# A change to a kernel

A Trainium2 kernel in Tile for eight cores. Each change is traced through the code before it is run; then its result is given, and at the end why.

## The inputs

From the reference program:

~~~python
D_MODEL = 1024
BATCH = 1
SEQ = 2048
DEPTH = 1
D_MIX = D_MODEL
D_RG = D_MIX // 2
D_ML = D_MIX - D_RG
RG_BLOCKS = 8
RG_BLOCK_DIM = D_RG // RG_BLOCKS
RG_C = 8.0
ML_HEADS = 4
ML_HEAD_DIM = D_ML // ML_HEADS
ML_CHUNK = 64
CONV_WIDTH = 4
D_FF = 4 * D_MODEL
EPS = 1e-6
SPLIT_SIZES = (D_RG, D_RG, D_ML, D_ML, D_ML, D_ML, ML_HEADS, ML_HEADS)
D_IN = sum(SPLIT_SIZES)
kernel_name = "hymba_rglru_mlstm_sandwich_layer"
_drawn_inputs = setup_float32
def setup_float32(seed: int = 0) -> dict:
    key = jax.random.key(0)
    ks = jax.random.split(key, 24)
    f32 = jnp.float32
    nrm = lambda k, shape, scale: jax.random.normal(k, shape, f32) * scale
    gain = lambda k, shape: 1.0 + 0.02 * jax.random.normal(k, shape, f32)
    u = jax.random.uniform(ks[9], (DEPTH, D_RG), f32, 0.9, 0.999)
    p = u ** (1.0 / RG_C)
    rg_lambda = jnp.log(p) - jnp.log1p(-p)
    ml_fgate_b = jnp.linspace(3.0, 6.0, ML_HEADS, dtype=f32)[None, :] + nrm(ks[13], (DEPTH, ML_HEADS), 0.1)
    return {
        "x": jax.random.normal(ks[0], (BATCH, SEQ, D_MODEL), f32),
        "pre_mix_gain": gain(ks[1], (DEPTH, D_MODEL)),
        "w_in": nrm(ks[2], (DEPTH, D_MODEL, D_IN), D_MODEL ** -0.5),
        "rg_conv_w": nrm(ks[3], (DEPTH, CONV_WIDTH, D_RG), CONV_WIDTH ** -0.5),
        "rg_conv_b": nrm(ks[4], (DEPTH, D_RG), 0.02),
        "rg_gate_r_w": nrm(ks[5], (DEPTH, RG_BLOCKS, RG_BLOCK_DIM, RG_BLOCK_DIM), RG_BLOCK_DIM ** -0.5),
        "rg_gate_r_b": nrm(ks[6], (DEPTH, D_RG), 0.02),
        "rg_gate_i_w": nrm(ks[7], (DEPTH, RG_BLOCKS, RG_BLOCK_DIM, RG_BLOCK_DIM), RG_BLOCK_DIM ** -0.5),
        "rg_gate_i_b": nrm(ks[8], (DEPTH, D_RG), 0.02),
        "rg_lambda": rg_lambda,
        "ml_conv_w": nrm(ks[10], (DEPTH, CONV_WIDTH, 2 * D_ML), CONV_WIDTH ** -0.5),
        "ml_conv_b": nrm(ks[11], (DEPTH, 2 * D_ML), 0.02),
        "ml_igate_b": nrm(ks[12], (DEPTH, ML_HEADS), 0.1),
        "ml_fgate_b": ml_fgate_b,
        "rg_out_gain": gain(ks[14], (DEPTH, D_RG)),
        "ml_out_gain": gain(ks[15], (DEPTH, D_ML)),
        "w_out": nrm(ks[16], (DEPTH, D_MIX, D_MODEL), D_MIX ** -0.5),
        "post_mix_gain": gain(ks[17], (DEPTH, D_MODEL)),
        "pre_mlp_gain": gain(ks[18], (DEPTH, D_MODEL)),
        "mlp_w_up": nrm(ks[19], (DEPTH, D_MODEL, D_FF), D_MODEL ** -0.5),
        "mlp_w_down": nrm(ks[20], (DEPTH, D_FF, D_MODEL), D_FF ** -0.5),
        "post_mlp_gain": gain(ks[21], (DEPTH, D_MODEL)),
    }
def setup_float32(seed=0):
    import zlib
    import numpy as np
    out = dict(_drawn_inputs(seed))
    spreads = {}
    factors = {'rg_gate_r_b': 8.0,
     'rg_gate_i_b': 8.0,
     'ml_conv_b': 6.159,
     'ml_igate_b': 200.0,
     'rg_out_gain': 94.843,
     'ml_out_gain': 83.651,
     'post_mix_gain': 10.297,
     'pre_mlp_gain': 41.835,
     'post_mlp_gain': 55.589}
    for name, (base, spread) in spreads.items():
        noise = np.random.default_rng([zlib.crc32(name.encode()), seed]).standard_normal(out[name].shape)
        drawn = base * np.exp(spread * noise) if base else spread * noise
        out[name] = __import__('jax').numpy.asarray(drawn.astype(out[name].dtype))
    for name, factor in factors.items():
        out[name] = (out[name] * factor).astype(out[name].dtype)
    return out
def setup_inputs():
    return {k: jnp.asarray(v).astype(jnp.bfloat16) for k, v in setup_float32(0).items()}
~~~

## The kernel

This version passes the check below. Parts that the changes do not touch are left out, as marked.

~~~python
from contextlib import ExitStack
import concourse.tile as tile
import concourse.bass as bass
from concourse import mybir
from concourse.replica_groups import get_cc_xor_peer_info
F32 = mybir.dt.float32
BF = mybir.dt.bfloat16
AF = mybir.ActivationFunctionType
OP = mybir.AluOpType
AX = mybir.AxisListType
NCORE = 8
T = 256
D = 1024
KT = 8
HALO = 3
TH = T + HALO
GROUP = [list(range(8))]
BIG = 1.0e30
LN_EPS = 1e-6
NW = 10
def input_shard_spec():
    return {}
def kernel(tc, ins, outs):
# ... lines 24 to 36 left out
    ):
        mx_guard = ExitStack()
        mx = mx_guard.enter_context(tc.sbuf_pool(name="mx", bufs=1))
        def pj(shape=(128, 512), dtype=F32, name="pj"):
            return ps.tile(list(shape), dtype, name=name, tag="pj", bufs=6)
        def tp(shape, dtype, name="tp"):
            return ps.tile(list(shape), dtype, name=name, tag="tp", bufs=2)
        def after(inst, *earlier):
            for e in earlier:
                tc.add_manual_dep(
                    inst.ins, e.ins.name,
                    mybir.DependencyInfo(mybir.DependencyClass.Sync, mybir.DependencyReason.DATA),
                    reason="paced load")
        V, S, G_, PE = nc.vector, nc.scalar, nc.gpsimd, nc.tensor
        h1 = apool.tile([128, 2, D], BF, name="h1")
        warm = h1[:, 0, 0:512]
        V.memset(warm, 0.0)
        sce = mx.tile([4, 8, 2], F32, name="sce")
        call = mx.tile([128, 8, 516], BF, name="call")
        ste = mx.tile([8, 8, 128], F32, name="ste")
# ... lines 57 to 60 left out
        def gather(dst, src, sem):
            return cc.remote_dma_broadcast_einops(dst, src, remote_sem=sem, repeat="R p f -> S p R f")
        xt = apool.tile([128, 2, D], BF, name="xt")
        xh = apool.tile([24, 128], BF, name="xh")
# ... lines 65 to 71 left out
        w_up = ins["mlp_w_up"][0].rearrange("(k p) f -> p k f", p=128)
        w_dn = ins["mlp_w_down"][0].rearrange("(k p) d -> p k d", p=128)
        loads = []
        def load8(name, src, k, *deps):
            t = wpool.tile([128, 4096], BF, name=name, tag="w8k", bufs=NW)
            v = t[:].rearrange("p (k e) -> p k e", k=k)
            d = nc.sync.dma_start(out=v, in_=src)
            after(d, *loads[-2:-1], *deps)
            loads.append(d)
            return v
        def load_win(name, c0):
            return load8(name, w_in[:, :, c0:c0 + 512], KT)
        gbc = {}
        for nm in ("pre_mix_gain", "post_mix_gain", "pre_mlp_gain", "post_mlp_gain"):
            gbc[nm] = cpool.tile([128, D], BF, name="g_" + nm)
        mog = cpool.tile([128, 512], BF, name="mog")
        S.dma_start(out=gbc["pre_mix_gain"][:], in_=ins["pre_mix_gain"][0:1, :].to_broadcast([128, D]))
        wif8 = wpool.tile([128, KT, 8], BF, name="wif8")
        nc.sync.dma_start(out=wif8[:], in_=w_in[:, :, 3072:3080])
        w_rx = load_win("w_rx", 0)
        prm = [cpool.tile([64, 128], BF, name="prm0"), cpool.tile([32, 128], BF, name="prm1")]
        V.memset(prm[0][:], 0.0)
        V.memset(prm[1][:], 0.0)
        gw = cpool.tile([128, 4, 2, 128], BF, name="gw")
# ... lines 96 to 98 left out
        def prow(key, src, eng, part):
            n = src.shape[0]
            r = fill[part]
            eng.dma_start(out=prm[part][r:r + n, :], in_=src)
            rows[key] = r + 64 * part
            fill[part] += n
        prow("rcw", ins["rg_conv_w"][0].rearrange("w (t c) -> (w t) c", c=128), S, 0)
        prow("mcw", ins["ml_conv_w"][0].rearrange("w (t c) -> (w t) c", c=128), S, 0)
        eps0 = cpool.tile([128, 1], F32, name="eps0")
        V.memset(eps0[:], 1.0)
        tch = cpool.tile([128, 1], F32, name="tch")
        S.activation(tch[:], eps0[:], AF.Sqrt)
        prow("mcb", ins["ml_conv_b"][0].rearrange("(t c) -> t c", c=128), S, 1)
        prow("lam", ins["rg_lambda"][0].rearrange("(t c) -> t c", c=128), S, 1)
        ident = cpool.tile([128, 128], BF, name="ident")
        G_.memset(ident[:], 0.0)
        G_.affine_select(out=ident[:], in_=ident[:], pattern=[[-1, 128]], compare_op=OP.not_equal,
                         fill=1.0, base=0, channel_multiplier=1)
        blk = cpool.tile([24, 3, 8], F32, name="blk")
        G_.memset(blk[:], 1.0)
        G_.affine_select(out=blk[:], in_=blk[:], pattern=[[-8, 3], [0, 8]], compare_op=OP.is_ge,
                         fill=0.0, base=0, channel_multiplier=1)
        G_.affine_select(out=blk[:], in_=blk[:], pattern=[[8, 3], [0, 8]], compare_op=OP.is_ge,
                         fill=0.0, base=7, channel_multiplier=-1)
        prow("gain", ins["pre_mix_gain"][0].rearrange("(k c) -> k c", c=128), G_, 0)
        prow("rcb", ins["rg_conv_b"][0].rearrange("(t c) -> t c", c=128), G_, 0)
        ifb_b = cpool.tile([36, 1], BF, name="ifb_b")
        G_.dma_start(out=ifb_b[32:36, :], in_=ins["ml_fgate_b"][0].rearrange("(h o) -> h o", o=1))
        prow("rbr", ins["rg_gate_r_b"][0].rearrange("(t c) -> t c", c=128), G_, 1)
        prow("rbi", ins["rg_gate_i_b"][0].rearrange("(t c) -> t c", c=128), G_, 1)
        gwd = []
        for gi, nm in enumerate(("rg_gate_r_w", "rg_gate_i_w")):
            src = ins[nm][0].rearrange("(t two) i j -> two i t j", two=2)
            for half in range(2):
                gwd.append(G_.dma_start(
                    out=gw[half * 64:(half + 1) * 64, :, gi, half * 64:(half + 1) * 64], in_=src[half]))
        prow("rog", ins["rg_out_gain"][0].rearrange("(t c) -> t c", c=128), G_, 1)
        G_.dma_start(out=ifb_b[0:4, :], in_=ins["ml_igate_b"][0].rearrange("(h o) -> h o", o=1))
        w_k = load8("w_k", w_in[:, :, 1536:2048], KT, gwd[3])
        w_v = load_win("w_v", 2048)
        w_q = load_win("w_q", 1024)
        w_rg = load_win("w_rg", 512)
        w_o = load_win("w_o", 2560)
        tab = cpool.tile([128, 16], F32, name="tab")
        V.memset(tab[:, 0:8], 1.0)
        V.memset(tab[:, 8:16], 0.0)
        pm = cpool.tile([128, 8], F32, name="pm")
        V.tensor_copy(pm[:], tab[:, bass.ds(8 - pid_dve, 8)])
        mhalf = cpool.tile([128, 4], F32, name="mhalf")
        V.memset(mhalf[:], -0.5)
        epsd = cpool.tile([128, 1], F32, name="epsd")
        V.memset(epsd[:], LN_EPS)
        onepe = cpool.tile([128, 1], F32, name="onepe")
        V.memset(onepe[:], 0.25 * (1.0 + 2.0 ** -23))
        wif = wpool.tile([128, KT, 36], BF, name="wif")
        V.memset(wif[:], 0.0)
        junk = apool.tile([128, D], BF, name="junk")
        pwm = pj((128, 512), F32, "pwm")
        def heat(n):
            for i in range(n):
                PE.matmul(pwm[:], lhsT=h1[:, 0, 0:128], rhs=warm, start=True, stop=True)
        heat(10)
        def rstd_of(ss, n, name):
            p, f = ss.shape
            t = wk.tile([p, f], F32, name=name + "_l")
            S.activation(t[:], ss, AF.Sqrt, bias=epsd[:p, :], scale=1.0 / n)
            o = wk.tile([p, f], F32, name=name)
            V.reciprocal(o[:], t[:])
            return o
        uT = mx.tile([128, KT, TH], BF, name="uT")
        cp = cpool.tile([128, 96], F32, name="cp")
        cpb = cpool.tile([128, 64], BF, name="cpb")
        pp0 = tp((128, 64), BF, "pp0")
        PE.transpose(pp0[:], prm[0][:], ident[:64, :64])
        def P(key, i):
            c = rows[key] + i
            return cp[:, c:c + 1]
        def P4(key, n=4):
            return cp[:, rows[key]:rows[key] + n]
        ssqs, ssh = [wk.tile([128, 1], F32, name="ssq") for b in range(2)], wk.tile([24, 1], F32, name="ssh")
        rsl = [wk.tile([128, 1], F32, name="rsl") for b in range(2)]
        rshl = wk.tile([24, 1], F32, name="rshl")
        psh = pj((24, 1), F32, "psh")
        xgs = [wk.tile([128, D], BF, name="xg", tag="xg") for b in range(2)]
        pts = [tp((128, KT, 128), BF, "pt") for b in range(2)]
        sl = [slice(HALO + b * 128, HALO + (b + 1) * 128) for b in range(2)]
        def x_sq(b):
            S.activation(junk[:], xt[:, b, :], AF.Square, accum_out=ssqs[b][:])
            S.activation(rsl[b][:], ssqs[b][:], AF.Sqrt, bias=epsd[:], scale=1.0 / D)
        def x_gain(b):
            V.tensor_tensor(xgs[b][:], xt[:, b, :], gbc["pre_mix_gain"][:], OP.mult)
        def x_scale(b):
            V.reciprocal(rsl[b][:], rsl[b][:])
            V.tensor_scalar(xgs[b][:], xgs[b][:], rsl[b][:], None, OP.mult)
            for k in range(KT):
                PE.transpose(pts[b][:, k, :], xgs[b][:, k * 128:(k + 1) * 128], ident[:])
# ... lines 195 to 215 left out
        xgh = wk.tile([24, 128], BF, name="xgh")
# ... lines 217 to 219 left out
        ifb = cpool.tile([36, 1], F32, name="ifb")
        nfb = cpool.tile([36, 1], F32, name="nfb")
        V.tensor_scalar(nfb[32:36, :], ifb_b[32:36, :], -1.0, None, OP.mult)
        def dgt(tag, name):
            return mx.tile([128, 16, 128], BF, name=name, tag=tag, bufs=1)
        def diag(eng, out, col0, nt, lo, hi):
            wv = cpb[:, col0:col0 + 4 * nt].rearrange("p (w t) -> p t w", w=4)
            for t in range(lo, hi):
                eng.tensor_tensor(out[:, 4 * (t % 4):4 * (t % 4) + 4, :], ident[:].unsqueeze(1).to_broadcast([128, 4, 128]),
                                  wv[:, t, :].unsqueeze(2).to_broadcast([128, 4, 128]), OP.mult)
# ... lines 230 to 232 left out
        nbr = cpool.tile([128, 4], F32, name="nbr")
        nbi = cpool.tile([128, 4], F32, name="nbi")
        hcb = cpool.tile([128, 8], F32, name="hcb")
        n8 = cpool.tile([128, 4], F32, name="n8")
        n8x = cpool.tile([128, 4], F32, name="n8x")
        def params_b():
# ... lines 239 to 243 left out
            ll = wk.tile([128, 4], F32, name="ll")
# ... lines 245 to 257 left out
        identf = cpool.tile([128, 128], F32, name="identf")
        G_.tensor_copy(identf[:], ident[:])
        sp = mx.tile([4, T], F32, name="sp")
        S.activation(sp[:], pif[32:36, :], AF.Softplus, bias=nfb[32:36, :], scale=-1.0)
        bigm = cpool.tile([128, 128], BF, name="bigm")
        G_.memset(bigm[:], 0.0)
        G_.affine_select(out=bigm[:], in_=bigm[:], pattern=[[1, 128]], compare_op=OP.is_ge,
                         fill=BIG, base=0, channel_multiplier=-1)
        dm = cpool.tile([4, 4, 9], F32, name="dm")
        G_.memset(dm[:], 0.0)
        G_.affine_select(out=dm[:], in_=dm[:], pattern=[[-1, 4], [0, 9]], compare_op=OP.not_equal,
                         fill=1.0, base=0, channel_multiplier=1)
        ones4 = cpool.tile([4, 128], F32, name="ones4")
        G_.memset(ones4[:], 1.0)
        vau = mx.tile([128, 2, 4, 129], BF, name="vau")
        G_.memset(vau[:, :, :, 128:129], 1.0)
        sel = cpool.tile([68, 4, 128], BF, name="sel")
# ... lines 275 to 278 left out
        G3 = mx.tile([68, T], BF, name="G3")
        G_.memset(G3[:], 0.0)
        onesb = cpool.tile([128, 128], BF, name="onesb")
        G_.memset(onesb[:], 1.0)
        diag(G_, dgk, rows["mcw"], 8, 4, 8)
        Fn = mx.tile([4, T], F32, name="Fn")
        gg = mx.tile([4, T], F32, name="gg")
        Gl = mx.tile([4, T], F32, name="Gl")
        sc = mx.tile([4, 2], F32, name="sc")
        ngm = mx.tile([4, 1], F32, name="ngm")
        kwr = sp
        def gates_a():
            V.tensor_tensor_scan(Fn[:], sp[:], sp[:], 0.0, OP.add, OP.max)
            V.scalar_tensor_tensor(gg[:], pif[0:4, :], ifb[0:4, :], Fn[:], OP.add, OP.add)
        def gates_b():
            V.tensor_tensor_scan(Gl[:], gg[:], gg[:], -3.0e38, OP.max, OP.max)
            V.tensor_scalar(sc[:, 0:1], Fn[:, T - 1:T], -1.0, None, OP.mult)
            scd = V.tensor_copy(sc[:, 1:2], Gl[:, T - 1:T])
            V.tensor_scalar(ngm[:], sc[:, 1:2], -1.0, None, OP.mult)
            inc = gather(sce[:], sc[:], s0)
            cc.wait_inc(s0, inc, acquire=[sce[:]])
            return scd
        def mm_ch(w, t, name="pc"):
            p = pj((128, TH), F32, name)
            for k in range(KT):
                PE.matmul(p[:], lhsT=w[:, k, t * 128:(t + 1) * 128], rhs=uT[:, k, :],
                          start=(k == 0), stop=(k == KT - 1))
            return p
        def evac(p, eng):
            u = wk.tile([128, TH], BF, name="cu", bufs=3)
            if eng is S:
                S.copy(u[:], p[:])
            else:
                eng.tensor_copy(u[:], p[:])
            return u
        def dconv(u, t, dg):
            y = pj((128, T), F32, "py")
            for w_ in range(4):
                PE.matmul(y[:], lhsT=dg[:, 4 * t + w_, :], rhs=u[:, w_:w_ + T], start=(w_ == 0), stop=(w_ == 3))
            return y
        kT = mx.tile([128, 4, T], BF, name="kT")
        qT = mx.tile([128, 4, T], BF, name="qT")
        st = mx.tile([128, 4, 2], F32, name="st")
        aa = mx.tile([128, 4, T], F32, name="aa")
        ix = mx.tile([128, 4, T], F32, name="ix")
        a2 = mx.tile([128, 4, T], F32, name="a2")
        rsum = mx.tile([128, 4], F32, name="rsum")
        def rg_post(t, y):
            xc = wk.tile([128, T], BF, name="xc", tag="t512", bufs=4)
            S.activation(xc[:], y[:], AF.Identity, bias=P("rcb", t))
            return xc
        def rg_gate_mm(t, xc):
            p = pj((128, 2, T), F32, "pg")
            for g in range(2):
                PE.matmul(p[:, g, :], lhsT=gw[:, t, g, :], rhs=xc[:], start=True, stop=True)
            return p
        def rg_gate_post(t, p, xc):
            er = wk.tile([128, T], F32, name="er", tag="t1k", bufs=4)
            S.activation(er[:], p[:, 0, :], AF.Tanh, bias=nbr[:, t:t + 1], scale=0.5, accum_out=rsum[:, t:t + 1])
            ei = wk.tile([128, T], F32, name="ei", tag="t1k", bufs=4)
            S.activation(ei[:], p[:, 1, :], AF.Tanh, bias=nbi[:, t:t + 1], scale=0.5)
            S.activation(aa[:, t, :], er[:], AF.Exp, bias=n8[:, t:t + 1], scale=n8[:, t:t + 1])
            G_.tensor_tensor(a2[:, t, :], aa[:, t, :], aa[:, t, :], OP.mult)
            V.scalar_tensor_tensor(ix[:, t, :], ei[:], 1.0, xc[:], OP.add, OP.mult)
        def rg_sqrt(t2):
            s2_ = slice(2 * t2, 2 * t2 + 2)
            S.activation(a2[:, s2_, :], a2[:, s2_, :], AF.Sqrt, bias=onepe[:], scale=-0.25)
            for t in range(2 * t2, 2 * t2 + 2):
                G_.tensor_tensor(ix[:, t, :], ix[:, t, :], a2[:, t, :], OP.mult)
        def rg_scan(t2):
            for t in range(2 * t2, 2 * t2 + 2):
                V.tensor_tensor_scan(a2[:, t, :], aa[:, t, :], ix[:, t, :], 0.0, OP.mult, OP.add)
        def qk_conv(u, t, dg, b0):
            y = pj((128, T), F32, "py")
            for w_ in range(4):
                PE.matmul(y[:], lhsT=dg[:, 4 * t + w_, :], rhs=u[:, w_:w_ + T], start=(w_ == 0), stop=(w_ == 3))
            return y, hcb[:, b0 + t:b0 + t + 1]
        def silu(dst, t, y):
            py, bias = y
            yb = wk.tile([128, T], BF, name="yb", tag="t512", bufs=4)
            S.activation(yb[:], py[:], AF.Identity, bias=bias)
            e = wk.tile([128, T], F32, name="e", tag="t1k", bufs=4)
            S.activation(e[:], yb[:], AF.Tanh)
            V.scalar_tensor_tensor(dst[:, t, :], e[:], 1.0, yb[:], OP.add, OP.mult)
# ... lines 363 to 369 left out
        p2 = mm_ch(w_rx, 2)
        u2 = evac(p2, V)
        gates_a()
        y1 = dconv(u1, 1, dgr)
# ... lines 374 to 387 left out
        x3 = rg_post(3, y3)
        g2 = rg_gate_mm(2, x2)
        rg_gate_post(2, g2, x2)
        S.activation(kwr[:], gg[:], AF.Exp, bias=ngm[:])
        pk1 = mm_ch(w_k, 1)
        uk1 = evac(pk1, V)
# ... lines 394 to 398 left out
        V.tensor_tensor(rsum[:], rsum[:], n8[:], OP.mult)
        V.tensor_tensor(rsum[:], rsum[:], n8x[:], OP.add)
        S.activation(st[:, :, 0], rsum[:], AF.Exp)
        pk2 = mm_ch(w_k, 2)
        uk2 = evac(pk2, V)
        yk1 = qk_conv(uk1, 1, dgk, 4)
        silu(kT, 1, yk1)
        ptk = tp((128, 4, 4), F32, "ptk")
        for b in range(2):
            PE.transpose(ptk[:, b, :], kwr[:, b * 128:(b + 1) * 128], identf[:4, :4])
            PE.transpose(ptk[:, 2 + b, :], gg[:, b * 128:(b + 1) * 128], identf[:4, :4])
        gt = mx.tile([128, 4, 4], F32, name="gt")
        V.tensor_copy(gt[:], ptk[:])
        def gtok(b, h):
            return gt[:, 2 + b, h:h + 1]
        Fm = mx.tile([4, 8], F32, name="Fm")
        V.tensor_tensor(Fm[:], sce[:, :, 0], pm[:4, :], OP.mult)
        cum = mx.tile([4, 8], F32, name="cum")
        V.tensor_tensor_scan(cum[:], ones4[:, :8], Fm[:], 0.0, OP.mult, OP.add)
        pk3 = mm_ch(w_k, 3)
        uk3 = evac(pk3, V)
        yk2 = qk_conv(uk2, 2, dgk, 4)
        silu(kT, 2, yk2)
        Dm = mx.tile([4, 8], F32, name="Dm")
        V.tensor_tensor(Dm[:], Fm[:], cum[:], OP.subtract)
        V.tensor_scalar(Dm[:], Dm[:], cum[:, 7:8], None, OP.add)
        tm = mx.tile([4, 8], F32, name="tm")
        V.tensor_tensor(tm[:], Dm[:], sce[:, :, 1], OP.add)
        mb = mx.tile([4, 8], F32, name="mb")
        V.tensor_scalar(mb[:], pm[:4, :], -1.0, BIG, OP.add, OP.mult)
        V.tensor_tensor(tm[:], tm[:], mb[:], OP.add)
        wr = mx.tile([4, 9], F32, name="wr")
        mi = wr[:, 8:9]
        mx8 = mx.tile([4, 1], F32, name="mx8")
        V.tensor_reduce(mx8[:], tm[:], AX.X, OP.max)
        V.tensor_tensor(mi, mx8[:], cum[:, 7:8], OP.max)
        nmi = mx.tile([4, 1], F32, name="nmi")
        V.tensor_scalar(nmi[:], mi, -1.0, None, OP.mult)
        G = mx.tile([4, T], F32, name="G")
        gr = mx.tile([4, T], F32, name="gr")
        V.tensor_scalar(G[:], Gl[:], mi, None, OP.max)
        def mm_tok(w, b):
            p = pj()
            for k in range(KT):
                PE.matmul(p[:], lhsT=uT[:, k, HALO + b * 128:HALO + (b + 1) * 128], rhs=w[:, k, :],
                          start=(k == 0), stop=(k == KT - 1))
            return p
        qs = mx.tile([128, 4, T], BF, name="qs")
        SP = [mx.tile([128, 384], BF, name="SP%d" % h) for h in range(4)]
        def att_g(h):
            pG = pj((128, T), F32, "pG")
            PE.matmul(pG[:], lhsT=sel[:, h, :], rhs=G3[:], start=True, stop=True)
            return pG
        def att_s(h):
            pS = pj((128, 384), F32, "pS")
            PE.matmul(pS[:, 0:T], lhsT=kT[:, h, 0:128], rhs=qT[:, h, :], start=True, stop=True)
            PE.matmul(pS[:, T:384], lhsT=kT[:, h, 128:T], rhs=qT[:, h, 128:T], start=True, stop=True)
            return pS
        def att_p(h, pG):
            w1 = wk.tile([128, T], BF, name="w1", tag="t512", bufs=4)
            arg = wk.tile([128, 384], F32, name="arg")
            ar3 = arg[:].rearrange("p (a s) -> p a s", a=3)[:, 0:3:2, :]
            V.scalar_tensor_tensor(arg[:, 0:128], pG[:, 0:128], gtok(0, h), bigm[:], OP.subtract, OP.add)
            V.scalar_tensor_tensor(arg[:, 256:384], pG[:, 128:256], gtok(1, h), bigm[:], OP.subtract, OP.add)
            S.activation(w1[:], pG[:], AF.Exp, bias=wB[:, h, 8:9], scale=-1.0)
            S.activation(arg[:, 128:256], pG[:, 128:256], AF.Exp, bias=gtok(0, h), scale=-1.0)
            S.activation(ar3, ar3, AF.Exp, scale=-1.0)
            return w1, arg
        def att_f(h, pS, w1, arg):
            V.tensor_tensor(SP[h][:], pS[:], arg[:], OP.mult)
            G_.tensor_tensor(qs[:, h, :], qT[:, h, :], w1[:], OP.mult)
        gel = mx.tile([128, 4, T], BF, name="gel")
        so = mx.tile([128, 2, 512], BF, name="so")
        def gate_mm(t2):
            p = pj((128, 2, T), F32, "pgt")
            for i in range(2):
                t = 2 * t2 + i
                for k in range(KT):
                    PE.matmul(p[:, i, :], lhsT=w_rg[:, k, t * 128:(t + 1) * 128], rhs=uT[:, k, HALO:],
                              start=(k == 0), stop=(k == KT - 1))
            return p
        def dg_c(h):
            G_.tensor_tensor(dgC[h // 2][:, (h % 2) * 8:(h % 2) * 8 + 8, :],
                             ident[:].unsqueeze(1).to_broadcast([128, 8, 128]),
                             wB[:, h, 0:8].unsqueeze(2).to_broadcast([128, 8, 128]), OP.mult)
        def o_gate(b):
            po = mm_tok(w_o, b)
            S.activation(so[:, b, :], po[:], AF.Tanh, scale=0.5)
            G_.tensor_scalar(so[:, b, :], so[:, b, :], 0.5, 0.5, OP.mult, OP.add)
# ... lines 488 to 490 left out
        S.activation(wr[:, 0:8], tm[:], AF.Exp, bias=nmi[:])
        S.copy(vau[:, 0, :, 0:128], pv0[:].rearrange("p (h e) -> p h e", h=4))
        pv1 = mm_tok(w_v, 1)
        S.copy(vau[:, 1, :, 0:128], pv1[:].rearrange("p (h e) -> p h e", h=4))
        wx = mx.tile([4, 4, 9], F32, name="wx")
        V.tensor_tensor(wx[:], dm[:], wr[:].unsqueeze(1).to_broadcast([4, 4, 9]), OP.mult)
        rg_sqrt(0)
        rg_sqrt(1)
        kw = mx.tile([128, 2, 4, 128], BF, name="kw")
        for b in range(2):
            pt = tp((128, 4, 128), BF, "ptkk")
            for h in range(4):
                PE.transpose(pt[:, h, :], kT[:, h, b * 128:(b + 1) * 128], ident[:])
            V.tensor_tensor(kw[:, b, :, :], pt[:], gt[:, b, :].unsqueeze(2).to_broadcast([128, 4, 128]), OP.mult)
        pq0 = mm_ch(w_q, 0)
        uq0 = evac(pq0, V)
# ... lines 507 to 509 left out
        V.tensor_tensor(G3[64:68, :], gr[:], G3[32:36, :], OP.subtract)
        pw = tp((128, 36), F32, "pw")
        PE.matmul(pw[:], lhsT=ones4[:], rhs=wx[:].rearrange("p a b -> p (a b)"), start=True, stop=True)
        cloc = mx.tile([128, 4, 129], BF, name="cloc")
        for hp in range(2):
            p = pj((128, 2, 129), F32, "pcl")
            for i in range(2):
                h = hp * 2 + i
                for b in range(2):
                    PE.matmul(p[:, i, :], lhsT=kw[:, b, h, :], rhs=vau[:, b, h, :],
                              start=(b == 0), stop=(b == 1))
            sent = V.tensor_copy(cloc[:, 2 * hp:2 * hp + 2, :], p[:])
        inc = gather(call[:], cloc[:].rearrange("p h e -> p (h e)"), s1)
        cc.wait_inc(s1, inc, acquire=[call[:]])
        wB = mx.tile([128, 4, 9], F32, name="wB")
        V.tensor_copy(wB[:], pw[:].rearrange("p (a b) -> p a b", a=4))
        dgC = [dgt("dg0", "dgC0"), dgt("dg1", "dgC1")]
        wo = [load8("wo%d" % n, w_out[:, :, n * 512:(n + 1) * 512], KT, scd) for n in range(2)]
        for nm in ("post_mix_gain", "pre_mlp_gain", "post_mlp_gain"):
            nc.sync.dma_start(out=gbc[nm][:], in_=ins[nm][0:1, :].to_broadcast([128, D]))
        nc.sync.dma_start(out=mog[:], in_=ins["ml_out_gain"][0:1, :].to_broadcast([128, 512]))
        wup = [load8("wup%d" % j, w_up[:, :, j * 512:(j + 1) * 512], KT) for j in range(2)]
        pq1 = mm_ch(w_q, 1)
        uq1 = evac(pq1, V)
        yq0 = qk_conv(uq0, 0, dgq, 0)
# ... lines 535 to 537 left out
        rg_scan(0)
        dg_c(0)
        pq2 = mm_ch(w_q, 2)
        uq2 = evac(pq2, V)
        yq1 = qk_conv(uq1, 1, dgq, 0)
        pG1 = att_g(1)
        silu(qT, 1, yq1)
        pg0 = gate_mm(0)
        pS0 = att_s(0)
        att_f(0, pS0, *f0)
        f1 = att_p(1, pG1)
        rg_scan(1)
        V.tensor_copy(st[:, :, 1], a2[:, :, T - 1])
        dg_c(1)
        pq3 = mm_ch(w_q, 3)
        uq3 = evac(pq3, V)
        yq2 = qk_conv(uq2, 2, dgq, 0)
        pG2 = att_g(2)
        silu(qT, 2, yq2)
        pst = tp((8, 128), F32, "pst")
        PE.transpose(pst[:], st[:].rearrange("p t s -> p (t s)"), identf[:])
        stt = mx.tile([8, 128], F32, name="stt")
        V.tensor_copy(stt[:], pst[:])
        inc = gather(ste[:], stt[:], s2)
        cc.wait_inc(s2, inc, acquire=[ste[:]])
        pS1 = att_s(1)
        att_f(1, pS1, *f1)
        f2_ = att_p(2, pG2)
        dg_c(2)
        o_gate(0)
        yq3 = qk_conv(uq3, 3, dgq, 0)
        pG3 = att_g(3)
        silu(qT, 3, yq3)
        pS2 = att_s(2)
        att_f(2, pS2, *f2_)
        f3 = att_p(3, pG3)
        dg_c(3)
        ms = Gl
        V.tensor_tensor(ms[:], Fn[:], G[:], OP.subtract)
        fl = Gl
        S.activation(fl[:], ms[:], AF.Exp)
        pg1 = gate_mm(1)
        pS3 = att_s(3)
        att_f(3, pS3, *f3)
        S.activation(gel[:, 0:2, :], pg0[:], AF.Gelu_apprx_tanh)
        S.activation(gel[:, 2:4, :], pg1[:], AF.Gelu_apprx_tanh)
        pfl = tp((128, 2, 4), F32, "pfl")
        for b in range(2):
            PE.transpose(pfl[:, b, :], fl[:, b * 128:(b + 1) * 128], identf[:4, :4])
        flt = mx.tile([128, 2, 4], F32, name="flt")
        V.tensor_scalar(flt[:], pfl[:], float(128 ** 0.5), None, OP.mult)
        psr = tp((128, 8, 8), F32, "psr")
        for c in range(8):
            PE.transpose(psr[:, c, :], ste[:, c, :], identf[:8, :8])
        am = mx.tile([128, 4, 8], F32, name="am")
        hm_ = mx.tile([128, 4, 8], F32, name="hm_")
        psv = psr[:].rearrange("p c (t s) -> p t c s", s=2)
        pmb = pm[:].unsqueeze(1).to_broadcast([128, 4, 8])
        V.tensor_scalar(am[:], psv[:, :, :, 0], -1.0, None, OP.add)
        V.tensor_tensor(hm_[:], psv[:, :, :, 1], pmb, OP.mult)
        V.tensor_tensor(am[:], am[:], pmb, OP.mult)
        V.tensor_scalar(am[:], am[:], 1.0, None, OP.add)
        V.memset(am[:, :, 0:1], 0.0)
        hs = mx.tile([128, 32], F32, name="hs")
        V.tensor_tensor_scan(hs[:], am[:].rearrange("p t c -> p (t c)"), hm_[:].rearrange("p t c -> p (t c)"),
                             0.0, OP.mult, OP.add)
        cin = mx.tile([128, 4, 129], BF, name="cin")
        for hp in range(2):
            p = pj((128, 2, 129), F32, "pci")
            for i in range(2):
                h = hp * 2 + i
                for c in range(8):
                    PE.matmul(p[:, i, :], lhsT=dgC[h // 2][:, (h % 2) * 8 + c, :],
                              rhs=call[:, c, h * 129:(h + 1) * 129], start=(c == 0), stop=(c == 7))
            S.copy(cin[:, 2 * hp:2 * hp + 2, :], p[:])
        yT = apool.tile([128, 8, T], BF, name="yT")
        yg = kw[:].rearrange("p b h e -> p (b h e)").rearrange("p (t s) -> p t s", t=4)
        sqs = []
        for t in range(4):
            V.tensor_tensor_scan(a2[:, t, :], aa[:, t, :], ix[:, t, :], hs[:, t * 8 + 7:t * 8 + 8], OP.mult, OP.add)
            V.tensor_tensor(yg[:, t, :], a2[:, t, :], gel[:, t, :], OP.mult)
            sq = wk.tile([128, T], BF, name="sq", tag="t512", bufs=4)
            S.activation(sq[:], yg[:, t, :], AF.Square)
            S.activation(yT[:, t, :], yg[:, t, :], AF.Identity, scale=P("rog", t))
            sqs.append(sq)
        wup += [load8("wup%d" % j, w_up[:, :, j * 512:(j + 1) * 512], KT, sent) for j in range(2, 8)]
        wdn = [load8("wdn%d" % j, w_dn[:, j * 4:(j + 1) * 4, :], 4) for j in range(8)]
        def rg_norm():
            pss = tp((128, 2), F32, "pss")
            for b in range(2):
                for t in range(4):
                    PE.matmul(pss[:, b:b + 1], lhsT=sqs[t][:, b * 128:(b + 1) * 128], rhs=onesb[:, 0:1],
                              start=(t == 0), stop=(t == 3))
            inv = cpool.tile([128, 2], F32, name="inv")
            epb = cpool.tile([128, 2], F32, name="epb")
            ivn = cpool.tile([128, 2], F32, name="ivn")
            ive = cpool.tile([128, 2], F32, name="ive")
            V.tensor_scalar(inv[:], pss[:], 1.0 / 512, LN_EPS, OP.mult, OP.add)
            V.tensor_scalar(epb[:], inv[:], LN_EPS, None, OP.mult)
            V.reciprocal(inv[:], inv[:])
            V.tensor_scalar(ivn[:], inv[:], 1.0 / 128, None, OP.mult)
            V.tensor_scalar(ive[:], inv[:], LN_EPS, None, OP.mult)
            return inv, epb, ivn, ive
        def ml_mm(b):
            pns = []
            for hp in range(2):
                pn = pj((128, 2, 129), F32, "pn")
                for i in range(2):
                    h = hp * 2 + i
                    offs = [128 * b] + ([256] if b == 1 else [])
                    for jb, off in enumerate(offs):
                        PE.matmul(pn[:, i, :], lhsT=SP[h][:, off:off + 128],
                                  rhs=vau[:, jb, h, :], start=(jb == 0), stop=False)
                    PE.matmul(pn[:, i, :], lhsT=qs[:, h, b * 128:(b + 1) * 128], rhs=cin[:, h, :],
                              start=False, stop=True)
                pns.append(pn)
            return pns
        def ml_post(b, pns):
            den = wk.tile([128, 4], F32, name="den")
            hmt = wk.tile([128, 4, 128], F32, name="hmt")
            nss = wk.tile([128, 4], F32, name="nss")
            for hp in range(2):
                S.activation(den[:, 2 * hp:2 * hp + 2], pns[hp][:, :, 128], AF.Abs)
            V.tensor_tensor(den[:], den[:], flt[:, b, :], OP.max)
            V.reciprocal(den[:], den[:])
            for h in range(4):
                V.scalar_tensor_tensor(hmt[:, h, :], pns[h // 2][:, h % 2, 0:128], den[:, h:h + 1],
                                       so[:, b, h * 128:(h + 1) * 128], OP.mult, OP.mult)
                S.activation(junk[:, 0:128], hmt[:, h, :], AF.Square, accum_out=nss[:, h:h + 1])
            return hmt, nss
        def ml_norm(b, hmt, nss):
            rm = wk.tile([128, 4], F32, name="rm")
            V.tensor_scalar(rm[:], nss[:], ivn[:, b:b + 1], ive[:, b:b + 1], OP.mult, OP.add)
            G_.tensor_tensor(rm[:], rm[:], mhalf[:], OP.pow)
            ym = wk.tile([128, 4, 128], BF, name="ym", tag="b1k")
            for h in range(4):
                V.scalar_tensor_tensor(ym[:, h, :], hmt[:, h, :], rm[:, h:h + 1], mog[:, h * 128:(h + 1) * 128],
                                       OP.mult, OP.mult)
            return ym
        def ml_tr(b, ym):
            pt = tp((128, 4, 128), BF, "pty")
            for h in range(4):
                PE.transpose(pt[:, h, :], ym[:, h, :], ident[:])
            S.copy(yT[:, 4:6, b * 128:(b + 1) * 128], pt[:, 0:2, :])
            V.tensor_copy(yT[:, 6:8, b * 128:(b + 1) * 128], pt[:, 2:4, :])
        vT = apool.tile([128, KT, T], BF, name="vT")
        ep2 = [cpool.tile([128, 1], F32, name="ep2_%d" % b) for b in range(2)]
        pos = {}
        def op_mm(b, half):
            for n in range(2):
                if half == 0:
                    pos[b, n] = pj((128, 512), F32, "po")
                for k in range(4 * half, 4 * half + 4):
                    PE.matmul(pos[b, n][:], lhsT=yT[:, k, b * 128:(b + 1) * 128], rhs=wo[n][:, k, :],
                              start=(k == 0), stop=(k == KT - 1))
        def vnorm(b):
            p2 = [pos[b, 0], pos[b, 1]]
            ss = wk.tile([128, 2], F32, name="ss2")
            for n in range(2):
                S.activation(junk[:, n * 512:(n + 1) * 512], p2[n][:], AF.Square, accum_out=ss[:, n:n + 1])
            s1_ = wk.tile([128, 1], F32, name="s1_")
            V.tensor_tensor(s1_[:], ss[:, 0:1], ss[:, 1:2], OP.add)
            rs = wk.tile([128, 1], F32, name="rs2")
            V.tensor_scalar(rs[:], s1_[:], 1.0 / D, epb[:, b:b + 1], OP.mult, OP.add)
            G_.tensor_tensor(rs[:], rs[:], mhalf[:, 0:1], OP.pow)
            vb = wk.tile([128, D], BF, name="vb", tag="xg")
            for n in range(2):
                c = slice(n * 512, (n + 1) * 512)
                tt = wk.tile([128, 512], BF, name="sandt", tag="b1k")
                V.scalar_tensor_tensor(tt[:], p2[n][:], rs[:], gbc["post_mix_gain"][:, c], OP.mult, OP.mult)
                V.tensor_tensor(h1[:, b, c], tt[:], xt[:, b, c], OP.add)
                V.tensor_tensor(vb[:, c], h1[:, b, c], gbc["pre_mlp_gain"][:, c], OP.mult)
            return vb
        def vtr(b, vb):
            for n in range(2):
                pt = tp((128, 4, 128), BF, "ptv")
                for k in range(4):
                    PE.transpose(pt[:, k, :], vb[:, (4 * n + k) * 128:(4 * n + k + 1) * 128], ident[:])
                S.copy(vT[:, 4 * n:4 * n + 2, b * 128:(b + 1) * 128], pt[:, 0:2, :])
                V.tensor_copy(vT[:, 4 * n + 2:4 * n + 4, b * 128:(b + 1) * 128], pt[:, 2:4, :])
        pn0 = ml_mm(0)
        inv, epb, ivn, ive = rg_norm()
        hm0 = ml_post(0, pn0)
        o_gate(1)
        pn1 = ml_mm(1)
        ym0 = ml_norm(0, *hm0)
        op_mm(0, 0)
        ml_tr(0, ym0)
        hm1 = ml_post(1, pn1)
        op_mm(0, 1)
        ym1 = ml_norm(1, *hm1)
        op_mm(1, 0)
        vb0 = vnorm(0)
        ml_tr(1, ym1)
        op_mm(1, 1)
        vtr(0, vb0)
        cc_guard.close()
        mx_guard.close()
        ml = stack.enter_context(tc.sbuf_pool(name="ml", bufs=1, reuse_waits="tile"))
        ffT = ml.tile([128, 32, T], BF, name="ffT")
        def up(p, f2, lo, hi):
            for i in range(2):
                f = 2 * f2 + i
                for k in range(KT):
                    PE.matmul(p[:, i, lo:hi], lhsT=wup[f // 4][:, k, (f % 4) * 128:(f % 4 + 1) * 128],
                              rhs=vT[:, k, lo:hi], start=(k == 0), stop=(k == KT - 1))
        def relu2(p, f2):
            rl = wk.tile([128, 2, T], BF, name="rl")
            S.activation(rl[:], p[:], AF.Relu)
            V.tensor_tensor(ffT[:, 2 * f2:2 * f2 + 2, :], rl[:], rl[:], OP.mult)
        NA = 4
        pua = [pj((128, 2, T), F32, "pu") for f2 in range(NA)]
        for f2 in range(NA):
            up(pua[f2], f2, 0, 128)
        vb1 = vnorm(1)
        vtr(1, vb1)
        for f2 in range(NA):
            up(pua[f2], f2, 128, T)
            relu2(pua[f2], f2)
        for b in range(2):
            ssq = wk.tile([128, 1], F32, name="ssq3")
            S.activation(junk[:], h1[:, b, :], AF.Square, accum_out=ssq[:])
            V.tensor_scalar(ep2[b][:], ssq[:], 1.0 / D, LN_EPS, OP.mult, OP.add)
            V.tensor_tensor(ep2[b][:], ep2[b][:], ep2[b][:], OP.mult)
            V.tensor_scalar(ep2[b][:], ep2[b][:], LN_EPS, None, OP.mult)
        for f2 in range(NA, 16):
            p = pj((128, 2, T), F32, "pu")
            up(p, f2, 0, T)
            relu2(p, f2)
        ov = out[0].rearrange("(c b p) d -> p c b d", c=8, b=2)
        every = [ml.tile([128, 7, D], BF, name="every%d" % b) for b in range(2)]
        obs = [ml.tile([128, D], BF, name="ob%d" % b) for b in range(2)]
        with tc.collective(replica_groups=GROUP, shared_outs=[every[0][:], every[1][:]], sems=2) as fc:
            fc.wait_entry_barrier(synchronizes=[every[0][:], every[1][:]])
            for b in range(2):
                ob = obs[b]
                ss = wk.tile([128, 2], F32, name="ss2")
                tt = wk.tile([128, D], BF, name="tt", tag="xg")
                ps2 = []
                for n in range(2):
                    c = slice(n * 512, (n + 1) * 512)
                    p = pj()
                    for f in range(32):
                        PE.matmul(p[:], lhsT=ffT[:, f, b * 128:(b + 1) * 128],
                                  rhs=wdn[f // 4][:, f % 4, c], start=(f == 0), stop=(f == 31))
                    S.activation(junk[:, c], p[:], AF.Square, scale=float(D ** -0.5), accum_out=ss[:, n:n + 1])
                    V.tensor_tensor(tt[:, c], p[:], gbc["post_mlp_gain"][:, c], OP.mult)
                    if n == 0:
                        V.tensor_tensor(ss[:, 0:1], ss[:, 0:1], ep2[b][:], OP.add)
                rs = wk.tile([128, 1], F32, name="rs2")
                S.activation(rs[:], ss[:, 1:2], AF.Sqrt, bias=ss[:, 0:1])
                V.reciprocal(rs[:], rs[:])
                for n in range(2):
# ... lines 791 to 807 left out
~~~

## The check

Each version is built for the chip and then run in the instruction-level simulator with its race detector on. The run must end, and the outputs must be finite and agree with the reference within bounds. A version can fail by a data race, a semaphore race, a deadlock, NaN or inf, wrong values, a read of memory that it has not written, or a refusal by the build. The simulator fills memory that was never written with NaN and refuses most reads of bytes that still belong to an earlier tile. Tile gives a tile its slot at its first write; tiles of one tag take their slots in the order in which the code first writes them, while other ready work may be reordered; a deadlock over slots is found when the kernel is built. The race detector takes semaphore waits and drains, with what follows from them, as order. Queue order serves between TensorE's matmuls and transposes, except in the row-tile case below; on another engine it does not order a compute instruction's write after an earlier compute instruction's read, whatever the distance. It also counts as data races, when nothing orders them, two engines on one PSUM bank and 32-partition quadrant, reads included; two matmuls from different row tiles of one tiling mode into one bank and quadrant; and two Pool instructions in which different Q7 cores both read or both write the same 16 partitions, the cores being counted from each operand's start partition. A wait on an engine's compute instruction covers its earlier compute instructions. Most reads of SBUF or PSUM bytes last written under another tensor's name are refused, padding included.

## Change 1, to the kernel above

~~~diff
--- before.py
+++ after.py
@@ -138,6 +138,9 @@
         w_v = load_win("w_v", 2048)
         w_q = load_win("w_q", 1024)
         w_rg = load_win("w_rg", 512)
+        for nm in ("post_mix_gain", "pre_mlp_gain", "post_mlp_gain"):
+            nc.sync.dma_start(out=gbc[nm][:], in_=ins[nm][0:1, :].to_broadcast([128, D]))
+        nc.sync.dma_start(out=mog[:], in_=ins["ml_out_gain"][0:1, :].to_broadcast([128, 512]))
         w_o = load_win("w_o", 2560)
         tab = cpool.tile([128, 16], F32, name="tab")
         V.memset(tab[:, 0:8], 1.0)
@@ -403,6 +406,10 @@
         uk2 = evac(pk2, V)
         yk1 = qk_conv(uk1, 1, dgk, 4)
         silu(kT, 1, yk1)
+        gm, g2, x2g = gbc["post_mix_gain"], gbc["pre_mlp_gain"], h1
+        for b in range(2):
+            G_.tensor_tensor(x2g[:, b, :], xt[:, b, :], g2[:], OP.mult)
+        G_.tensor_tensor(g2[:], gm[:], g2[:], OP.mult)
         ptk = tp((128, 4, 4), F32, "ptk")
         for b in range(2):
             PE.transpose(ptk[:, b, :], kwr[:, b * 128:(b + 1) * 128], identf[:4, :4])
@@ -523,12 +530,9 @@
         cc.wait_inc(s1, inc, acquire=[call[:]])
         wB = mx.tile([128, 4, 9], F32, name="wB")
         V.tensor_copy(wB[:], pw[:].rearrange("p (a b) -> p a b", a=4))
-        dgC = [dgt("dg0", "dgC0"), dgt("dg1", "dgC1")]
+        dgC = [dgt("dg0", "dgC0"), dgt("dg2", "dgC1")]
         wo = [load8("wo%d" % n, w_out[:, :, n * 512:(n + 1) * 512], KT, scd) for n in range(2)]
-        for nm in ("post_mix_gain", "pre_mlp_gain", "post_mlp_gain"):
-            nc.sync.dma_start(out=gbc[nm][:], in_=ins[nm][0:1, :].to_broadcast([128, D]))
-        nc.sync.dma_start(out=mog[:], in_=ins["ml_out_gain"][0:1, :].to_broadcast([128, 512]))
-        wup = [load8("wup%d" % j, w_up[:, :, j * 512:(j + 1) * 512], KT) for j in range(2)]
+        wup = [load8("wup0", w_up[:, :, 0:512], KT, sent)]
         pq1 = mm_ch(w_q, 1)
         uq1 = evac(pq1, V)
         yq0 = qk_conv(uq0, 0, dgq, 0)
@@ -557,7 +561,7 @@
         pst = tp((8, 128), F32, "pst")
         PE.transpose(pst[:], st[:].rearrange("p t s -> p (t s)"), identf[:])
         stt = mx.tile([8, 128], F32, name="stt")
-        V.tensor_copy(stt[:], pst[:])
+        sent2 = V.tensor_copy(stt[:], pst[:])
         inc = gather(ste[:], stt[:], s2)
         cc.wait_inc(s2, inc, acquire=[ste[:]])
         pS1 = att_s(1)
@@ -571,21 +575,22 @@
         pS2 = att_s(2)
         att_f(2, pS2, *f2_)
         f3 = att_p(3, pG3)
-        dg_c(3)
+        cin = mx.tile([128, 4, 129], BF, name="cin")
+        for hp in range(2):
+            p = pj((128, 2, 129), F32, "pci")
+            for i in range(2):
+                h = hp * 2 + i
+                for c in range(8):
+                    PE.matmul(p[:, i, :], lhsT=dgC[h // 2][:, (h % 2) * 8 + c, :],
+                              rhs=call[:, c, h * 129:(h + 1) * 129], start=(c == 0), stop=(c == 7))
+            (S.copy if hp else V.tensor_copy)(cin[:, 2 * hp:2 * hp + 2, :], p[:])
+        pg1 = gate_mm(1)
+        pS3 = att_s(3)
+        att_f(3, pS3, *f3)
         ms = Gl
         V.tensor_tensor(ms[:], Fn[:], G[:], OP.subtract)
         fl = Gl
         S.activation(fl[:], ms[:], AF.Exp)
-        pg1 = gate_mm(1)
-        pS3 = att_s(3)
-        att_f(3, pS3, *f3)
-        S.activation(gel[:, 0:2, :], pg0[:], AF.Gelu_apprx_tanh)
-        S.activation(gel[:, 2:4, :], pg1[:], AF.Gelu_apprx_tanh)
-        pfl = tp((128, 2, 4), F32, "pfl")
-        for b in range(2):
-            PE.transpose(pfl[:, b, :], fl[:, b * 128:(b + 1) * 128], identf[:4, :4])
-        flt = mx.tile([128, 2, 4], F32, name="flt")
-        V.tensor_scalar(flt[:], pfl[:], float(128 ** 0.5), None, OP.mult)
         psr = tp((128, 8, 8), F32, "psr")
         for c in range(8):
             PE.transpose(psr[:, c, :], ste[:, c, :], identf[:8, :8])
@@ -601,26 +606,31 @@
         hs = mx.tile([128, 32], F32, name="hs")
         V.tensor_tensor_scan(hs[:], am[:].rearrange("p t c -> p (t c)"), hm_[:].rearrange("p t c -> p (t c)"),
                              0.0, OP.mult, OP.add)
-        cin = mx.tile([128, 4, 129], BF, name="cin")
-        for hp in range(2):
-            p = pj((128, 2, 129), F32, "pci")
-            for i in range(2):
-                h = hp * 2 + i
-                for c in range(8):
-                    PE.matmul(p[:, i, :], lhsT=dgC[h // 2][:, (h % 2) * 8 + c, :],
-                              rhs=call[:, c, h * 129:(h + 1) * 129], start=(c == 0), stop=(c == 7))
-            S.copy(cin[:, 2 * hp:2 * hp + 2, :], p[:])
         yT = apool.tile([128, 8, T], BF, name="yT")
         yg = kw[:].rearrange("p b h e -> p (b h e)").rearrange("p (t s) -> p t s", t=4)
+        for t in range(4):
+            V.tensor_tensor_scan(a2[:, t, :], aa[:, t, :], ix[:, t, :], hs[:, t * 8 + 7:t * 8 + 8], OP.mult, OP.add)
+        o_gate(1)
+        S.activation(gel[:, 0:2, :], pg0[:], AF.Gelu_apprx_tanh)
+        S.activation(gel[:, 2:4, :], pg1[:], AF.Gelu_apprx_tanh)
+        S.activation(tch[:], eps0[:], AF.Sqrt)
+        pfl = tp((128, 2, 4), F32, "pfl")
+        for b in range(2):
+            PE.transpose(pfl[:, b, :], fl[:, b * 128:(b + 1) * 128], identf[:4, :4])
+        flt = mx.tile([128, 2, 4], F32, name="flt")
+        V.tensor_scalar(flt[:], pfl[:], float(128 ** 0.5), None, OP.mult)
         sqs = []
         for t in range(4):
-            V.tensor_tensor_scan(a2[:, t, :], aa[:, t, :], ix[:, t, :], hs[:, t * 8 + 7:t * 8 + 8], OP.mult, OP.add)
             V.tensor_tensor(yg[:, t, :], a2[:, t, :], gel[:, t, :], OP.mult)
             sq = wk.tile([128, T], BF, name="sq", tag="t512", bufs=4)
             S.activation(sq[:], yg[:, t, :], AF.Square)
-            S.activation(yT[:, t, :], yg[:, t, :], AF.Identity, scale=P("rog", t))
             sqs.append(sq)
-        wup += [load8("wup%d" % j, w_up[:, :, j * 512:(j + 1) * 512], KT, sent) for j in range(2, 8)]
+        for t in range(4):
+            if t < 2:
+                G_.tensor_scalar(yT[:, t, :], yg[:, t, :], P("rog", t), None, OP.mult)
+            else:
+                S.activation(yT[:, t, :], yg[:, t, :], AF.Identity, scale=P("rog", t))
+        wup += [load8("wup%d" % j, w_up[:, :, j * 512:(j + 1) * 512], KT, sent2) for j in range(1, 8)]
         wdn = [load8("wdn%d" % j, w_dn[:, j * 4:(j + 1) * 4, :], 4) for j in range(8)]
         def rg_norm():
             pss = tp((128, 2), F32, "pss")
@@ -654,25 +664,27 @@
             return pns
         def ml_post(b, pns):
             den = wk.tile([128, 4], F32, name="den")
-            hmt = wk.tile([128, 4, 128], F32, name="hmt")
+            z = wk.tile([128, 4, 128], BF, name="z")
+            zm = wk.tile([128, 4, 128], BF, name="zm")
             nss = wk.tile([128, 4], F32, name="nss")
             for hp in range(2):
                 S.activation(den[:, 2 * hp:2 * hp + 2], pns[hp][:, :, 128], AF.Abs)
+                V.tensor_tensor(z[:, 2 * hp:2 * hp + 2, :], pns[hp][:, :, 0:128],
+                                so[:, b, hp * 256:(hp + 1) * 256].rearrange("p (h e) -> p h e", h=2), OP.mult)
             V.tensor_tensor(den[:], den[:], flt[:, b, :], OP.max)
             V.reciprocal(den[:], den[:])
+            G_.tensor_tensor(zm[:].rearrange("p h e -> p (h e)"), z[:].rearrange("p h e -> p (h e)"), mog[:], OP.mult)
             for h in range(4):
-                V.scalar_tensor_tensor(hmt[:, h, :], pns[h // 2][:, h % 2, 0:128], den[:, h:h + 1],
-                                       so[:, b, h * 128:(h + 1) * 128], OP.mult, OP.mult)
-                S.activation(junk[:, 0:128], hmt[:, h, :], AF.Square, accum_out=nss[:, h:h + 1])
-            return hmt, nss
-        def ml_norm(b, hmt, nss):
+                S.activation(junk[:, 0:128], z[:, h, :], AF.Square, scale=den[:, h:h + 1], accum_out=nss[:, h:h + 1])
+            return zm, den, nss
+        def ml_norm(b, zm, den, nss):
             rm = wk.tile([128, 4], F32, name="rm")
-            V.tensor_scalar(rm[:], nss[:], ivn[:, b:b + 1], ive[:, b:b + 1], OP.mult, OP.add)
-            G_.tensor_tensor(rm[:], rm[:], mhalf[:], OP.pow)
+            S.activation(rm[:], nss[:], AF.Sqrt, bias=ive[:, b:b + 1], scale=ivn[:, b:b + 1])
+            V.reciprocal(rm[:], rm[:])
+            V.tensor_tensor(rm[:], rm[:], den[:], OP.mult)
             ym = wk.tile([128, 4, 128], BF, name="ym", tag="b1k")
             for h in range(4):
-                V.scalar_tensor_tensor(ym[:, h, :], hmt[:, h, :], rm[:, h:h + 1], mog[:, h * 128:(h + 1) * 128],
-                                       OP.mult, OP.mult)
+                V.tensor_scalar(ym[:, h, :], zm[:, h, :], rm[:, h:h + 1], None, OP.mult)
             return ym
         def ml_tr(b, ym):
             pt = tp((128, 4, 128), BF, "pty")
@@ -690,40 +702,44 @@
                 for k in range(4 * half, 4 * half + 4):
                     PE.matmul(pos[b, n][:], lhsT=yT[:, k, b * 128:(b + 1) * 128], rhs=wo[n][:, k, :],
                               start=(k == 0), stop=(k == KT - 1))
+        rsv = [wk.tile([128, 1], F32, name="rsv") for b in range(2)]
         def vnorm(b):
-            p2 = [pos[b, 0], pos[b, 1]]
             ss = wk.tile([128, 2], F32, name="ss2")
             for n in range(2):
-                S.activation(junk[:, n * 512:(n + 1) * 512], p2[n][:], AF.Square, accum_out=ss[:, n:n + 1])
-            s1_ = wk.tile([128, 1], F32, name="s1_")
-            V.tensor_tensor(s1_[:], ss[:, 0:1], ss[:, 1:2], OP.add)
-            rs = wk.tile([128, 1], F32, name="rs2")
-            V.tensor_scalar(rs[:], s1_[:], 1.0 / D, epb[:, b:b + 1], OP.mult, OP.add)
-            G_.tensor_tensor(rs[:], rs[:], mhalf[:, 0:1], OP.pow)
+                S.activation(junk[:, n * 512:(n + 1) * 512], pos[b, n][:], AF.Square, scale=float(D ** -0.5),
+                             accum_out=ss[:, n:n + 1])
+                if n == 0:
+                    V.tensor_tensor(ss[:, 0:1], ss[:, 0:1], epb[:, b:b + 1], OP.add)
+            S.activation(rsv[b][:], ss[:, 1:2], AF.Sqrt, bias=ss[:, 0:1])
+            V.reciprocal(rsv[b][:], rsv[b][:])
             vb = wk.tile([128, D], BF, name="vb", tag="xg")
             for n in range(2):
                 c = slice(n * 512, (n + 1) * 512)
-                tt = wk.tile([128, 512], BF, name="sandt", tag="b1k")
-                V.scalar_tensor_tensor(tt[:], p2[n][:], rs[:], gbc["post_mix_gain"][:, c], OP.mult, OP.mult)
-                V.tensor_tensor(h1[:, b, c], tt[:], xt[:, b, c], OP.add)
-                V.tensor_tensor(vb[:, c], h1[:, b, c], gbc["pre_mlp_gain"][:, c], OP.mult)
+                V.scalar_tensor_tensor(vb[:, c], pos[b, n][:], rsv[b][:], g2[:, c], OP.mult, OP.mult)
             return vb
         def vtr(b, vb):
             for n in range(2):
-                pt = tp((128, 4, 128), BF, "ptv")
+                pt = tp((128, 4, 128), F32, "ptv")
                 for k in range(4):
-                    PE.transpose(pt[:, k, :], vb[:, (4 * n + k) * 128:(4 * n + k + 1) * 128], ident[:])
+                    c = slice((4 * n + k) * 128, (4 * n + k + 1) * 128)
+                    PE.matmul(pt[:, k, :], lhsT=x2g[:, b, c], rhs=ident[:], start=True, stop=False)
+                    PE.matmul(pt[:, k, :], lhsT=vb[:, c], rhs=ident[:], start=False, stop=True)
                 S.copy(vT[:, 4 * n:4 * n + 2, b * 128:(b + 1) * 128], pt[:, 0:2, :])
                 V.tensor_copy(vT[:, 4 * n + 2:4 * n + 4, b * 128:(b + 1) * 128], pt[:, 2:4, :])
+        def resid(b):
+            for n in range(2):
+                c = slice(n * 512, (n + 1) * 512)
+                tt = wk.tile([128, 512], BF, name="sandt", tag="b1k")
+                V.scalar_tensor_tensor(tt[:], pos[b, n][:], rsv[b][:], gm[:, c], OP.mult, OP.mult)
+                V.tensor_tensor(h1[:, b, c], tt[:], xt[:, b, c], OP.add)
         pn0 = ml_mm(0)
+        hm0 = ml_post(0, pn0)
+        pn1 = ml_mm(1)
         inv, epb, ivn, ive = rg_norm()
-        hm0 = ml_post(0, pn0)
-        o_gate(1)
-        pn1 = ml_mm(1)
         ym0 = ml_norm(0, *hm0)
+        hm1 = ml_post(1, pn1)
         op_mm(0, 0)
         ml_tr(0, ym0)
-        hm1 = ml_post(1, pn1)
         op_mm(0, 1)
         ym1 = ml_norm(1, *hm1)
         op_mm(1, 0)
@@ -731,6 +747,7 @@
         ml_tr(1, ym1)
         op_mm(1, 1)
         vtr(0, vb0)
+        resid(0)
         cc_guard.close()
         mx_guard.close()
         ml = stack.enter_context(tc.sbuf_pool(name="ml", bufs=1, reuse_waits="tile"))
@@ -751,6 +768,7 @@
             up(pua[f2], f2, 0, 128)
         vb1 = vnorm(1)
         vtr(1, vb1)
+        resid(1)
         for f2 in range(NA):
             up(pua[f2], f2, 128, T)
             relu2(pua[f2], f2)
~~~

### Trace

1. Hunks in order.
 - Hunk 1 moves three gain loads and `mog` earlier on the sync queue.
 - Hunk 2 adds `gm`, `g2`, `x2g` and three Pool multiplies into `h1` and `g2`.
 - Hunk 3 moves `dgC1` from tag `dg1` to `dg2`, drops the old gain loads, and loads only `wup0`, paced by `sent`.
 - Hunk 4 names `sent2`.
 - Hunk 5 deletes `dg_c(3)`, moves the `cin` block up to that place, and moves `pg1`, `pS3`, `ms` and the Gelus.
 - Hunk 6 drops the old `cin` block, splits the scan loop, moves `o_gate(1)` up, puts two `yT` columns on Pool and loads `wup1` to `wup7`.
 - Hunk 7 rewrites `ml_post` and `ml_norm` with `z` and `zm`.
 - Hunk 8 rewrites `vnorm` and `vtr`, and adds `rsv` and `resid`; call order changes.
 - Hunks 9 and 10 add `resid(0)` and `resid(1)`.

2. Gain loads. Are the `gbc` tiles and `mog` used before the new place? They are declared next to `load_win`, and their first reads are the new Pool multiplies, `ml_post` and, for `post_mlp_gain`, the last loop's `V.tensor_tensor` into `tt`. All come after the loads in the code. Closed by `nc.sync.dma_start(out=gbc[nm][:], ...)`.

3. Name `g2`. Earlier, `g2 = rg_gate_mm(2, x2)` is consumed by `rg_gate_post(2, g2, x2)`, before the rebinding. No printed later line rebinds `g2`, so `vnorm` finds the gain. The printed code never reads `gbc["pre_mlp_gain"]` after the in-place product except as `g2`. `gm` stays unmodified for `resid`.

4. `x2g = h1`. `h1` also feeds `heat`, whose matmuls read columns 0:512. Those reads precede the Pool write as tracked accesses, and `pwm` is only ballast. Does `resid(0)` destroy an operand of `vtr(1)`? `resid(0)` writes `h1[:, 0, c]`, while `vtr(1)` reads `x2g[:, 1, c]`. `resid(1)` follows `vtr(1)`. No clobber.

5. Hunk 3, loads. Tag `w8k` has 10 slots. First writes are `w_rx`, `w_k`, `w_v`, `w_q`, `w_rg`, `w_o`, `wo0`, `wo1`, `wup0`, `wup1` (ten), then `wup2` takes the slot of `w_rx`, long dead. The next ones wait for `w_k`, `w_v` and so on, all last read before `ml_mm`. `wup` ends as 1 + 7 = 8 entries, as `wup[f // 4]` needs.

6. Hunk 3, tag `dg2`. The tags of `dgr`, `dgk` and `dgq` are in left-out lines. If `dg2` held `dgq`, the first write of `dgC[1]`, in `dg_c(2)`, would wait for `qk_conv(uq3, 3, dgq, 0)`. That convolution needs `uq3` and a `pj` slot, which ACT and Vector free rather than Pool work behind `dg_c(2)`. No cycle shows in the printed lines.

7. Hunk 5, who writes `dgC`. The writer is `G_.tensor_tensor(dgC[h // 2][:, (h % 2) * 8:(h % 2) * 8 + 8, :], ...)`.
 - h=0 writes `dgC[0]` rows 0..7.
 - h=1 writes `dgC[0]` rows 8..15.
 - h=2 writes `dgC[1]` rows 0..7.
 - h=3 would write `dgC[1]` rows 8..15.
 The kept calls are `dg_c(0)`, `dg_c(1)` and `dg_c(2)`. The line `dg_c(3)` is removed; does some hunk add it again? Reading all added lines, none does.

8. Could a left-out line hold it? `dgC` exists only from hunk 3 onward. The one gap between there and the `cin` block is lines 535 to 537. Three things must come from there: `pG0` from `att_g(0)`, the `silu` of `yq0` into `qT` row 0, and `f0`. That fills three lines. The printed old version also called `dg_c(3)` itself, so a second hidden call has no purpose.

9. The reads, by hand: `PE.matmul(p[:, i, :], lhsT=dgC[h // 2][:, (h % 2) * 8 + c, :], ...)`.
 - hp=0, i=0, c=0: `dgC[0]` row 0, written.
 - hp=1, i=0, c=7: `dgC[1]` row 7, written by `dg_c(2)`.
 - hp=1, i=1, c=0: `dgC[1]` row 8, never written under the name `dgC1`; c=7 reads row 15, the same.
 Bytes 2048 to 4095 per partition of the 4096-byte tile therefore hold either the earlier `dg2` tile's diagonals or, if the tag is fresh, the NaN fill. Either way the matmul reads bytes that its tile never wrote. This is on every schedule.

10. Remaining: moved `cin` before `hs`. `call` is acquired by `cc.wait_inc(s1, inc, acquire=[call[:]])` earlier, and `cin`'s copies (Vector for hp=0, ACT for hp=1) read PSUM and write SBUF legally.

11. Split scans and Gelus. `a2` for the four t is written before `yg` reads it, and `flt` is written before `ml_post`. `fl` reuses `Gl` after `G` has been computed from it. The Pool `tensor_scalar` on `yT` has SBUF operands only.

12. `ml_post`. `z` takes one PSUM input (`pns`) and one SBUF input (`so`), both shaped [128, 2, 128]. The Trainium skill's page "PSUM — Partial Sum Buffer" allows at most one PSUM tensor input for a VectorE instruction, and that holds. `zm` is computed on Pool from SBUF alone. `z` plus `zm` is 2 KiB per buffer, equal to the old `hmt`. `den` is last read in `ml_norm(0)`, before `ml_post(1)`.

13. `vtr`. Tile `pt` is 4 × 128 × 4 = 2048 bytes, one bank. Group k has `start=True` with `x2g`, then `start=False` with `vb`. The start of k=1 clears the whole bank's bits, so it must follow the second matmul of k=0. Two TensorE instructions on one bank keep queue order, so each group is finished first. The product with `ident` gives features on partitions, the same as a transpose.

14. `pj` slots. At `up(pua[...])` the live tiles are `pos[1,0]` and `pos[1,1]` until `resid(1)`, plus four `pu`, six in all. `resid(0)` frees `pos[0,*]` before. It fits. `rsv` has two tiles; `rsv[1]` is first written in `vnorm(1)`, after `resid(0)` has read `rsv[0]`.

15. Weighing. The only fault found is the lost `dg_c(3)`: the h=3 matmuls of the `cin` block read rows 8..15 of `dgC1`, which nothing writes. It is certain on every schedule, and it precedes any value comparison. Had the bytes been accepted, head 3's incoming state would be wrong or NaN, but the refused read should come first. The forecast is a read of memory that was never written or still belongs to another tile.

Verdict before the run: it reads memory that it has not written, or goes out of bounds (chance of passing: 3 in 100).

### Result

The version read memory that it had not written, or went out of bounds.

~~~text
concourse.bass_interp.WorkerFailure: Worker process crashed during simulation: 1 (exit code 1), 4 (exit code 1), 6 (exit code 1), 7 (exit code 1), 8 (exit code 1)
Worker 1 raised RuntimeError: Attempt to read data for sbuf tensor dgC1_694 (id: 135) accessed memory that's potentially conflicting with
- dgr_284 (line 227, id: 55)
(The other workers' errors are in this exception's `raised`, and on stderr.)
~~~

## Trying a fix

Step 9, with steps 7 and 8, found this fault. `dgC1_694` (id 135) is its `dgC[1]`; `dgr_284` (id 55, line 227) is the earlier `dg2` tile whose diagonals remain in rows 8 to 15. The repair must restore `dg_c(3)` before the `cin` matmuls.

~~~diff
--- before.py
+++ after.py
@@ -576,4 +576,5 @@
         att_f(2, pS2, *f2_)
         f3 = att_p(3, pG3)
+        dg_c(3)
         cin = mx.tile([128, 4, 129], BF, name="cin")
         for hp in range(2):
~~~

With `dg_c(3)` back, four calls write 8 rows each, which covers all 32 rows that the `cin` matmuls read. The call needs only `ident` and `wB`, so its Pool work waits for nothing behind those matmuls, and it adds no tile. What the crash may have hidden is the accumulating `vtr`, the in-place gain product, the bf16 `z` path and the left-out lines; the printed orders and six `pj` slots fit. Chance of passing: 88 in 100.

The patched version passed the check.

The run confirms that the one restored call was enough for this check; the patched version was not run on a chip. It cures the fault, since head 3's `wB` weights now reach the matmuls, and keeps the moved `cin` block. It gives up only the removal of one Pool call, on which the h = 3 matmuls now wait. Directly after `dg_c(2)` would be another place. The other hunks were not tested one by one.

## Why change 1 failed

The check refuses most reads of bytes last written under another tensor's name. A one-slot tag hands its bytes to the next tile without clearing them, so the new tile's own writers have to cover whatever its readers take. Before the change `dg_c(3)` stood ahead of the `cin` block and filled the last quarter of the `dgC` rows; a wait for the earlier calls could not replace it.

A chip would be harmed (not run). By the code, head 3's incoming state would be summed with the old conv diagonals in place of the `wB` weights, giving wrong numbers without an error.

The trace in hindsight. Steps 7 and 9 decided it, and both hold.

Step 6 rested on left-out lines ("If `dg2` held `dgq`"); the message shows that `dgr` held those bytes. Step 9 left two cases open, an earlier tile or the NaN fill; the message settles it as the earlier tile. Step 8 guessed at the contents of the left-out lines 535 to 537; the refusal bears out that no hidden call exists. Steps 10 to 14 name no second fault, and the patched version carries the same lines and passes.

To carry over. When a change drops or moves one of several indexed writer calls, or moves the block that reads their tile, list every call that still fills the tile ahead of the reads and match its index ranges against the reads, last index included. A tile sharing a one-slot tag keeps the earlier tile's bytes wherever a call was lost.
